# A change to a kernel

A Trainium2 kernel in raw Bass. Each change is traced through the code before it is run; then its result is given, and at the end why.

## The inputs

From the reference program:

~~~python
D_MODEL = 1024
BATCH = 1
SEQ = 1024
DEPTH = 1
CHUNK = 64
N_META = 16
Q_BLOCK = 128
NEG_INF = -1e30
RMS_EPS = 1e-6
ROPE_BASE = 10000.0
MLA_HEADS = 8
MLA_Q_LORA = 256
MLA_KV_LORA = 128
MLA_NOPE = 64
MLA_ROPE = 32
MLA_V = 64
DSA_HEADS = 8
DSA_HEAD_DIM = 64
IDX_HEADS = 8
IDX_DIM = 64
K_SEL_MAX = 256
REL_BUCKETS = 32
REL_MAX_DIST = 128
N_GROUPS = 4
EXPERTS_PER_GROUP = 8
N_EXPERTS = N_GROUPS * EXPERTS_PER_GROUP
TOP_K_EXPERTS = 2
D_EXPERT = 256
MOE_BLOCK = 128
IN_SPLITS = (
    MLA_Q_LORA,
    MLA_KV_LORA,
    MLA_ROPE,
    DSA_HEADS * DSA_HEAD_DIM,
    DSA_HEADS * DSA_HEAD_DIM,
    DSA_HEADS * DSA_HEAD_DIM,
    IDX_HEADS * IDX_DIM,
    IDX_DIM,
    IDX_HEADS,
    D_MODEL,
    D_MODEL,
)
IN_COLS = (MLA_Q_LORA + MLA_KV_LORA + MLA_ROPE + 3 * DSA_HEADS * DSA_HEAD_DIM
           + IDX_HEADS * IDX_DIM + IDX_DIM + IDX_HEADS + 2 * D_MODEL)
kernel_name = "hybrid_mla_dsa_hmoe_chunk_causal"
_drawn_inputs = setup_inputs
def setup_inputs(seed: int = 0) -> dict:
    key = jax.random.key(seed)
    ks = jax.random.split(key, 24)
    f32 = jnp.float32
    nrm = lambda k, shape, fan: jax.random.normal(k, shape, f32) * (fan ** -0.5)
    gain = lambda k, shape: 1.0 + 0.05 * jax.random.normal(k, shape, f32)
    H_A_OUT = MLA_HEADS * MLA_V
    H_B_OUT = DSA_HEADS * DSA_HEAD_DIM
    return {
        "x": jax.random.normal(ks[0], (BATCH, SEQ, D_MODEL), f32),
        "meta_tokens": jax.random.normal(ks[1], (N_META, D_MODEL), f32),
        "norm_mix_g": gain(ks[2], (DEPTH, D_MODEL)),
        "w_in": nrm(ks[3], (DEPTH, D_MODEL, IN_COLS), D_MODEL),
        "mla_cq_norm_g": gain(ks[4], (DEPTH, MLA_Q_LORA)),
        "mla_ckv_norm_g": gain(ks[5], (DEPTH, MLA_KV_LORA)),
        "w_mla_uq": nrm(ks[6], (DEPTH, MLA_Q_LORA, MLA_HEADS * (MLA_NOPE + MLA_ROPE)), MLA_Q_LORA),
        "w_mla_ukv": nrm(ks[7], (DEPTH, MLA_KV_LORA, MLA_HEADS * (MLA_NOPE + MLA_V)), MLA_KV_LORA),
        "w_branch_a": nrm(ks[8], (DEPTH, H_A_OUT, D_MODEL), H_A_OUT),
        "w_branch_b": nrm(ks[9], (DEPTH, H_B_OUT, D_MODEL), H_B_OUT),
        "w_out": nrm(ks[10], (DEPTH, D_MODEL, D_MODEL), D_MODEL),
        "rel_bias": 0.5 * jax.random.normal(ks[11], (REL_BUCKETS, DSA_HEADS), f32),
        "norm_ffn_g": gain(ks[12], (DEPTH, D_MODEL)),
        "w_router_group": nrm(ks[13], (DEPTH, D_MODEL, N_GROUPS), D_MODEL),
        "b_router_group": 0.01 * jax.random.normal(ks[14], (DEPTH, N_GROUPS), f32),
        "w_router_expert": nrm(ks[15], (DEPTH, D_MODEL, N_EXPERTS), D_MODEL),
        "b_router_expert": 0.01 * jax.random.normal(ks[16], (DEPTH, N_EXPERTS), f32),
        "w_exp_gate": nrm(ks[17], (DEPTH, N_EXPERTS, D_MODEL, D_EXPERT), D_MODEL),
        "w_exp_up": nrm(ks[18], (DEPTH, N_EXPERTS, D_MODEL, D_EXPERT), D_MODEL),
        "w_exp_down": nrm(ks[19], (DEPTH, N_EXPERTS, D_EXPERT, D_MODEL), D_EXPERT),
        "norm_final_g": gain(ks[20], (D_MODEL,)),
    }
def setup_inputs(seed=0):
    import zlib
    import numpy as np
    out = dict(_drawn_inputs(seed))
    spreads = {}
    factors = {'mla_cq_norm_g': 3.721,
     'mla_ckv_norm_g': 3.914,
     'b_router_group': 13.826,
     'b_router_expert': 13.754,
     'rel_bias': 3.605}
    for name, (base, spread) in spreads.items():
        noise = np.random.default_rng([zlib.crc32(name.encode()), seed]).standard_normal(out[name].shape)
        drawn = base * np.exp(spread * noise) if base else spread * noise
        out[name] = __import__('jax').numpy.asarray(drawn.astype(out[name].dtype))
    for name, factor in factors.items():
        out[name] = (out[name] * factor).astype(out[name].dtype)
    return out
~~~

## The kernel

This version passes the check below. Parts that the changes do not touch are left out, as marked.

~~~python
from contextlib import ExitStack
import numpy as np
import concourse.bass as bass
from concourse import mybir
ALU = mybir.AluOpType
ACT = mybir.ActivationFunctionType
AX = mybir.AxisListType
F32 = mybir.dt.float32
F32R = mybir.dt.float32r
BF16 = mybir.dt.bfloat16
I32 = mybir.dt.int32
P = 128
D = 1024
# ... lines 14 to 25 left out
NG, EPG, NE, FE = 4, 8, 32, 256
# ... lines 27 to 47 left out
    half = ROPE // 2
    inv = np.float32(10000.0) ** (-np.arange(half, dtype=np.float32) / np.float32(half))
    ang = np.arange(L, dtype=np.float32)[:, None] * inv[None, :].astype(np.float32)
    for at, table in ((K_COS, np.cos(ang)), (K_SIN, np.sin(ang))):
# ... lines 52 to 64 left out
def hybrid_layer(nc, a, out):
    ctx = ExitStack()
    with ctx:
        base = (nc.sbuf_base if isinstance(nc.sbuf_base, int) else nc.sbuf_base()) + 31 & ~31
        def at(name, shape, dt, off):
            return nc.alloc_sbuf_tensor_at(name, shape, dt, offset=base + off)
# ... lines 71 to 90 left out
        ps = ctx.enter_context(nc.psum_tensor("ps", [P, 8, 512], F32))
# ... lines 92 to 107 left out
        R_H, R_Q, R_K, R_V = 12288, 12288 + 33280, 12288 + 33280 + 32768, 12288 + 2 * 33280 + 32768
# ... lines 109 to 135 left out
        R_OT = small[0]
# ... lines 137 to 189 left out
        first = 1
# ... lines 191 to 273 left out
        with block() as blk:
            @blk.sync
            def _(sp):
# ... lines 277 to 287 left out
                sp.dma_start(gmixb[:, :], a["norm_mix_g"].to_broadcast([P, D])).then_inc(s_gb, 16)
# ... lines 289 to 488 left out
            def kv_copy(copy, u, n, done):
                kind, i, part = kv_jobs[n]
                bank = ps[:, 4 + n % 4, :]
                if kind == "k":
                    lo, hi = THIRD[part]
                    copy(KTa[0:NOPE, i + u, lo:hi], bank[NOPE * u:NOPE * (u + 1), 0:hi - lo]).then_inc(done, 1)
                elif n % 2 == u:
                    r = min(P, L - P * i)
                    copy(Va[0:r, i, :], bank[0:r, :]).then_inc(done, 1)
            @blk.scalar
            def _(act):
                def lead(p):
# ... lines 501 to 503 left out
                    act.copy(g_lead[p % 2][:, :, :], g_raw[p % 2][:, :, :]).then_inc(s_wh, 1)
                def rows_lead(b):
                    r = rows[b]
                    for half in range(2):
# ... lines 508 to 510 left out
                        act.copy(hHi[:, 4 * half:4 * half + 4, cols[b]:cols[b] + r], src).then_inc(s_hh, 1)
                def idx_out(n):
# ... lines 513 to 519 left out
                    else:
                        lo, hi = thirds[part]
                        act.copy(wiT[64:72, lo:hi], bank[64:72, 0:hi - lo]).then_inc(s_wp, 1)
                        for u in range(2):
                            act.copy(KiHi[64 * u:64 * (u + 1), lo:hi], bank[0:64, 0:hi - lo]).then_inc(s_ie, 1)
                def job_out(q, n):
# ... lines 526 to 534 left out
                    elif kind == "k":
                        act.copy(dst, src).then_inc(s_ge, 1)
                    else:
                        act.copy(stage[n % 4][0:hi - lo, 0:256], ps[0:hi - lo, item_bank(q), 0:256]).then_inc(s_ge, 1)
                    if n == first_job[p] + 1 and 3 <= p < NP - 1:
                        lead(p + 1)
                def latents_out(q, b):
# ... lines 542 to 546 left out
                    act.copy(lrn[b % 2][0:r, :], bank[:, 0:LR]).then_inc(s_lsq, 1)
# ... lines 548 to 552 left out
                    else:
                        act.copy(ss[0:r, 2 * b:2 * b + 1], con[0:r, 0:1]).then_inc(s_lsq, 1)
# ... lines 555 to 559 left out
                def latent_rows_out(q, b):
                    r, bank = rows[b], ps[:, item_bank(q), :]
                    act.wait_ge(s_gj, q + 1)
                    if b < NB:
                        for k in range(2):
                            act.activation(cqT[:, k, P * b:P * (b + 1)], bank[:, P * k:P * (k + 1)], ACT.Copy,
                                           scale=gcq[:, k:k + 1]).then_inc(s_lc, 1)
                    act.activation(ckvT[:, cols[b]:cols[b] + r], bank[:, 256:256 + r], ACT.Copy,
                                   scale=gckv[:, 0:1]).then_inc(s_lc, 1)
                    act.copy(krT[NOPE:QKD, cols[b]:cols[b] + r], bank[NOPE:QKD, 384:384 + r]).then_inc(s_ge, 1)
                for b in range(9):
# ... lines 571 to 575 left out
                    if b == 0:
                        act.wait_ge(s_relp, 3)
                        act.copy(relf[:, :], flat[0:H, 4 * 512:4 * 512 + REL]).then_inc(s_relc, 1)
# ... lines 579 to 588 left out
                act.copy(kw_lead[:, :, :], kw_raw[:, :, :]).then_inc(s_kwh, 1)
# ... lines 590 to 606 left out
                for q in range(EARLY, NI):
                    kind, n = items[q]
                    if kind == "job":
                        job_out(q, n)
                        if n == EARLY + 1:
                            act.wait_ge(s_lrw, 16)
                            act.copy(lr_lead[:, :, :], lr_raw[:, :, :]).then_inc(s_lrh, 1)
# ... lines 614 to 618 left out
                for k in range(2):
                    act.copy(KH[k][NOPE:QKD, :], krT[NOPE:QKD, :]).then_inc(s_h0, 1)
# ... lines 621 to 627 left out
                for n in range(len(kv_jobs)):
                    act.wait_ge(s_kv, n + 1)
                    kv_copy(act.copy, 0, n, s_kva)
                    if n == 2:
                        act.wait_ge(s_qea, NB)
                        act.copy(q_lead[0][0:QKD, :], QTa[0:QKD, 0, :]).then_inc(s_h0, 1)
                    if n == 4:
                        act.wait_ge(s_kva, 3)
                        act.copy(KH[0][0:NOPE, :], KTa[0:NOPE, 0, :]).then_inc(s_h0, 1)
            @blk.gpsimd
            def _(pool):
                def rest(p):
                    pool.wait_ge(s_wh, p + 1)
                    pool.tensor_tensor(g_rest[p % 2][:, :, :], g_raw[p % 2][:, :, :],
                                       g_lead[p % 2][:, :, :].bitcast(F32), ALU.subtract).then_inc(s_wl, 1)
# ... lines 643 to 690 left out
                pool.tensor_tensor(kw_rest[:, :, :], kw_raw[:, :, :], kw_lead[:, :, :].bitcast(F32),
                                   ALU.subtract).then_inc(s_kwl, 1)
                rest(4)
                pool.wait_ge(s_lrh, 1)
                pool.tensor_tensor(lr_rest[:, :, :], lr_raw[:, :, :], lr_lead[:, :, :].bitcast(F32),
                                   ALU.subtract).then_inc(s_lrl, 1)
# ... lines 697 to 707 left out
            def _(dve):
                def rows_rest(b):
                    r = rows[b]
                    for half in range(2):
# ... lines 712 to 715 left out
                        dve.tensor_tensor(hLo[:, own[0], own[1]], src, hHi[:, own[0], own[1]].bitcast(F32),
                                          ALU.subtract).then_inc(s_hl, 1)
                def rest(p):
                    dve.wait_ge(s_wh, p + 1)
                    dve.tensor_tensor(g_rest[p % 2][:, :, :], g_raw[p % 2][:, :, :],
                                      g_lead[p % 2][:, :, :].bitcast(F32), ALU.subtract).then_inc(s_wl, 1)
# ... lines 722 to 741 left out
                for n, (kind, p, t, part) in enumerate(idx_jobs):
                    bank = ps[:, 4 + n % 4, :]
                    dve.wait_ge(s_ie, 2 * (n + 1))
                    if kind == "q":
                        for u in range(2):
                            c, j = slice(512 * part, 512 * (part + 1)), 4 * p + 2 * t + u
                            lead = Qi2[64 * u:64 * (u + 1), j, c].bitcast(F32)
                            dve.tensor_tensor(Qi2[64 * (1 - u):64 * (2 - u), j, c],
                                              bank[64 * u:64 * (u + 1), :], lead, ALU.subtract).then_inc(s_il, 1)
                    else:
                        lo, hi = thirds[part]
                        for u in range(2):
                            dve.tensor_tensor(KiLo[64 * u:64 * (u + 1), lo:hi], bank[0:64, 0:hi - lo],
                                              KiHi[0:64, lo:hi].bitcast(F32), ALU.subtract).then_inc(s_il, 1)
# ... lines 756 to 837 left out
                for k in range(2):
                    dve.tensor_tensor(KL[k][NOPE:QKD, :], krT[NOPE:QKD, :], KH[k][NOPE:QKD, :].bitcast(F32),
                                      ALU.subtract).then_inc(s_h1, 1)
# ... lines 841 to 859 left out
                for n in range(len(kv_jobs)):
                    dve.wait_ge(s_kv, n + 1)
                    kv_copy(dve.tensor_copy, 1, n, s_kvd)
                    if n == 4:
                        dve.wait_ge(s_h0, 3)
                        dve.tensor_tensor(q_rest[0][0:QKD, :], QTa[0:QKD, 0, :], q_lead[0][0:QKD, :].bitcast(F32),
                                          ALU.subtract).then_inc(s_h1, 1)
                    if n == 7:
                        dve.wait_ge(s_h0, 4)
                        dve.tensor_tensor(KL[0][0:NOPE, :], KTa[0:NOPE, 0, :], KH[0][0:NOPE, :].bitcast(F32),
                                          ALU.subtract).then_inc(s_h1, 1)
# ... lines 871 to 892 left out
        s_qr, s_kr, s_vd, s_tb = ([sem(f"s_{nm}{k}") for k in range(2)] for nm in ("qr", "kr", "vd", "tb"))
# ... lines 894 to 912 left out
        for s in range(NSS + 2):
# ... lines 914 to 918 left out
            if s < NSS:
                ahead = {0: 4 * s + 5, 1: 4 * s + 6, 3: 4 * s + 7} if s % 2 == 0 else \
# ... lines 921 to 954 left out
        with block() as blk:
# ... lines 956 to 984 left out
            def _(pe):
# ... lines 986 to 1030 left out
                def turn(k):
                    kind, s, t = turns[k]
                    if kind == "p" and t == 0:
                        pe.wait_ge(s_ex, 4 * s + 4)
                        pe.wait_ge(s_z, 8 if s < 2 * H + 1 else 12)
                    if kind == "q":
                        pe.wait_ge(s_ot, s + 1)
                    if kind == "o":
                        pe.wait_ge(s_om, s + 1)
                    if before_on_bank[k] is not None:
                        emptied(before_on_bank[k])
                    if wide_before[k] is not None:
                        g = wide_before[k]
                        if sparse(g // 4):
                            pe.wait_ge(s_mx, g - 8 * H + 1)
                        else:
                            pe.wait_ge(s_ex, g + 1)
                    bank = bank_of(k)
                    for b in range(low(s, t) // P if kind == "p" else 0, 4):
                        dst = bank[:, P * b:P * (b + 1)]
                        if kind == "p":
                            mm = pe.transpose(dst, px(s, 4 * (s % 2) + b)[:, P * t:P * (t + 1)], ident)
                        elif kind == "q":
                            mm = pe.transpose(dst, oT[s % 2][:, P * b:P * (b + 1)], ident)
                        else:
                            mm = pe.transpose(dst, otok[s % 2][:, P * b:P * (b + 1)], ident)
                    mm.then_inc(s_t, 1)
# ... lines 1058 to 1080 left out
            def _(act):
# ... lines 1082 to 1094 left out
                for k in range(len(turns)):
                    kind, s, t = turns[k]
                    if kind == "p":
# ... lines 1098 to 1101 left out
                        act.copy(pH[n % RING][:, lo:512], bank_of(k)[:, lo:512]).then_inc(s_ld, 1)
                    for before in pv_after[k]:
# ... lines 1104 to 1109 left out
                        act.copy(oT[done % 2][:, :], ps[:, 7, :]).then_inc(s_ot, 1)
                    if kind == "o":
                        act.wait_ge(s_t, k + 1)
                        to, j = (ObT, s // 4 - 4) if sparse(s) else (OaT, s // 4)
                        act.copy(to[:, j, 512 * (s % 2):512 * (s % 2 + 1)], bank_of(k)).then_inc(s_oe, 1)
# ... lines 1115 to 1117 left out
            def _(dve):
# ... lines 1119 to 1150 left out
                for k in range(len(turns)):
# ... lines 1152 to 1154 left out
                    if kind == "p":
# ... lines 1156 to 1163 left out
                        dve.tensor_tensor(pL[n % RING][:, lo:512], bank_of(k)[:, lo:512],
                                          pH[n % RING][:, lo:512].bitcast(F32), ALU.subtract).then_inc(s_rs, 1)
# ... lines 1166 to 1174 left out
            def _(pool):
# ... lines 1176 to 1186 left out
                def values(hh):
# ... lines 1188 to 1198 left out
                    pool.tensor_tensor(to[:, 0:8, VD:2 * VD], raw[:, 0:8, :], to[:, 0:8, 0:VD].bitcast(F32),
                                       ALU.subtract).then_inc(s_vr, 1)
                    pool.tensor_tensor(to[0:META, 8, VD:2 * VD], raw[0:META, 8, :], to[0:META, 8, 0:VD].bitcast(F32),
                                       ALU.subtract).then_inc(s_vr, 1)
                def queries(hh):
                    k = hh % 2
                    if hh < H:
                        pool.tensor_copy(q_lead[k][0:QKD, :], QTa[0:QKD, hh, :]).then_inc(s_hl, 1)
                        pool.wait_ge(s_hl, 2 * hh - 1)
                        pool.tensor_tensor(q_rest[k][0:QKD, :], QTa[0:QKD, hh, :], q_lead[k][0:QKD, :].bitcast(F32),
                                           ALU.subtract).then_inc(s_hr, 1)
                    else:
# ... lines 1211 to 1213 left out
                        pool.tensor_tensor(QS[k][64:128, :], QR[k][64:128, :], QS[k][64:128, :].bitcast(F32),
                                           ALU.subtract).then_inc(s_hr, 1)
                        pool.wait_ge(s_hr, 2 * hh - 1)
                def keys(hh):
# ... lines 1218 to 1225 left out
                    pool.tensor_tensor(KL[k][0:rows_k, :], raw, KH[k][0:rows_k, :].bitcast(F32),
                                       ALU.subtract).then_inc(s_hr, 1)
# ... lines 1228 to 1255 left out
        def wo_leading(act, n):
            half, lo, hi = wo_part[n]
            act.copy(wo_lead[n][:, :, :], wo[half][:, :, lo:hi]).then_inc(s_ow, 1)
        def wo_remainder(dve, n):
            half, lo, hi = wo_part[n]
            dve.wait_ge(s_ow, n + 1)
            dve.tensor_tensor(wo_rest[half][:, :, lo:hi], wo[half][:, :, lo:hi],
                              wo_lead[n][:, :, :].bitcast(F32), ALU.subtract).then_inc(s_ol, 1)
# ... lines 1264 to 1291 left out
        with block() as blk:
            @blk.sync
            def _(sp):
# ... lines 1295 to 1319 left out
                sp.dma_start(gffn[:, :], a["norm_ffn_g"].to_broadcast([P, D])).then_inc(s_gf, 16)
# ... lines 1321 to 1394 left out
            def _(act):
                def weights_lead(m):
# ... lines 1397 to 1400 left out
                    act.copy(wb_lead[m % 2][:, :, :, :], wbr[m // 2 % 2][:, :, :, P * (m % 2):P * (m % 2 + 1)]
                             ).then_inc(s_bh, 1)
                def rows_lead(br, part, k):
                    c = slice(512 * part, 512 * (part + 1))
                    act.copy(o_lead[br][:, k:k + 2, c], (OaT, ObT)[br][:, k:k + 2, c]).then_inc(s_oh, 1)
                def turn(b):
                    act.wait_ge(s_t2, 2 * b + 1)
                    if b >= 2:
                        act.wait_ge(s_rp, b - 1)
                    act.copy(x2T[b % 2][:, 0:4, :], ps[:, 4, :].rearrange("p (k n) -> p k n", k=4)).then_inc(s_t2a, 1)
                def leading(b):
# ... lines 1412 to 1414 left out
                    act.copy(y_lead[b % 2][:, :, :], yT[:, :, P * b:P * (b + 1)]).then_inc(s_yh, 1)
# ... lines 1416 to 1431 left out
                for b in range(NB):
# ... lines 1433 to 1438 left out
                    turn(b)
            @blk.vector
            def _(dve):
                def weights_rest(m):
                    dve.wait_ge(s_bh, m + 1)
                    c = slice(P * (m % 2), P * (m % 2 + 1))
                    dve.tensor_tensor(wb_rest[m // 2 % 2][:, :, :, c], wbr[m // 2 % 2][:, :, :, c],
                                      wb_lead[m % 2][:, :, :, :].bitcast(F32), ALU.subtract).then_inc(s_bl, 1)
                def rows_rest(n):
# ... lines 1448 to 1450 left out
                    dve.tensor_tensor(o_rest[br][:, k:k + 2, c], (OaT, ObT)[br][:, k:k + 2, c],
                                      o_lead[br][:, k:k + 2, c].bitcast(F32), ALU.subtract).then_inc(s_ol2, 1)
# ... lines 1453 to 1462 left out
                def turn(b):
                    dve.wait_ge(s_t2, 2 * b + 2)
                    if b >= 2:
                        dve.wait_ge(s_rp, b - 1)
                    dve.tensor_copy(x2T[b % 2][:, 4:8, :],
                                    ps[:, 5, :].rearrange("p (k n) -> p k n", k=4)).then_inc(s_t2d, 1)
# ... lines 1469 to 1479 left out
                def remainder(b):
# ... lines 1481 to 1483 left out
                    dve.tensor_tensor(y_rest[b % 2][:, :, :], yT[:, :, P * b:P * (b + 1)],
                                      y_lead[b % 2][:, :, :].bitcast(F32), ALU.subtract).then_inc(s_yl, 1)
# ... lines 1486 to 1505 left out
                for b in range(NB):
# ... lines 1507 to 1517 left out
                    turn(b)
# ... lines 1519 to 1521 left out
            def _(pool):
# ... lines 1523 to 1528 left out
                for b in range(NB):
                    pool.wait_ge(s_s2, b + 1)
                    pool.tensor_scalar(var[:, b:b + 1], ss[:, b:b + 1], 1.0 / D, EPS, ALU.mult,
                                       ALU.add).then_inc(s_v2, 1)
                    pool.wait_ge(s_v2, b + 1)
                    pool.tensor_tensor(rstd[:, b:b + 1], var[:, b:b + 1], nhalf[:, b:b + 1],
                                       ALU.pow).then_inc(s_r2, 1)
# ... lines 1536 to 1542 stand in the diff
        wgu=[at(f"wgu{k}", [P, 2, KT, FE], F32, R_K + 24576 * k) for k in range(U)],
        wd=[at(f"wd{k}", [P, 2, D], F32, R_K + 24576 * k + 16384) for k in range(U)],
        iw=a["w_exp_gate"][0].rearrange("e (p k) f -> e p k f", k=KT),
        uw=a["w_exp_up"][0].rearrange("e (p k) f -> e p k f", k=KT),
        dw=a["w_exp_down"][0].rearrange("e (p k) d -> e p k d", k=2),
        WG=[sem(f"m_wg{u}") for u in range(U)],
        WD=[sem(f"m_wd{u}") for u in range(U)],
        end=R_K + 24576 * U)
def load_gate_up(sp, wts, n, u):
    for c, name in enumerate(("iw", "uw")):
        src = wts[name][n] if isinstance(n, int) else wts[name][bass.ds(n, 1)].rearrange("e p k f -> (e p) k f")
        sp.dma_start(wts["wgu"][u][:, c, :, :], src).then_inc(wts["WG"][u], 16)
def load_down(sp, wts, n, u):
    src = wts["dw"][n] if isinstance(n, int) else wts["dw"][bass.ds(n, 1)].rearrange("e p k d -> (e p) k d")
    sp.dma_start(wts["wd"][u][:, :, :], src).then_inc(wts["WD"][u], 16)
def moe_tables(nc, a, at, sem, block, ps, con, rl, upperb, onesb, R_H, R_K, wts, xn2_d, s_xos):
    EARLY, LATE, SMALL = 0, 1, 2
    home = [R_K + 2 * 24576, R_K + 3 * 24576, R_H + 9216]
# ... lines 1561 to 1581 left out
    both = t(EARLY, "r_both", NB, NE, dt=BF16)
# ... lines 1583 to 1606 left out
    keep = R_H
# ... lines 1608 to 1611 left out
    xs = [at(f"xs{k}", [P, D], F32, R_K + 24576 * U + 4096 * k) for k in range(U)]
    w_lead = [at(f"w_lead{k}", [P, 2, 2, FE], F32R, wts["end"] + 16384 + 4096 * k) for k in range(4)]
    s_rt, s_rx, s_rk, s_ab, s_sl, s_tt, s_xz = map(
        sem, ["s_rt", "s_rx", "s_rk", "s_ab", "s_sl", "s_tt", "s_xz"])
    wts["G"] = [sem(f"m_g{u}") for u in range(U)]
    wts["m_wl"] = sem("m_wl")
# ... lines 1618 to 1620 left out
    def loads(sp):
        for u in range(2):
            load_gate_up(sp, wts, u, u)
        for u in range(2):
            load_down(sp, wts, u, u)
        sp.wait_ge(wts["G"][1], 16)
        load_gate_up(sp, wts, 2, 2)
        load_down(sp, wts, 2, 2)
        sp.wait_ge(s_sl, 3)
        load_gate_up(sp, wts, 3, 3)
        load_down(sp, wts, 3, 3)
    def exponents(act):
# ... lines 1633 to 1635 left out
        act.wait_ge(wts["WG"][0], 32)
        for part in range(4):
            act.copy(w_lead[part][:, :, :, :], wts["wgu"][0][:, :, 2 * part:2 * part + 2, :]
                     ).then_inc(wts["m_wl"], 1)
    def gathers(pool):
# ... lines 1641 to 1646 left out
        for u in range(U):
            pool.indirect_dma_start(out=xs[u][:, :], out_offset=None, in_=xn2_d,
                                    in_offset=bass.IndirectOffsetOnAxis(ap=tok_i[:, u:u + 1], axis=0),
                                    bounds_check=T - 1, oob_is_err=False).then_inc(wts["G"][u], 16)
# ... lines 1651 to 1710 left out
    def choose(dve):
# ... lines 1712 to 1739 left out
        dve.tensor_tensor(e4[:, :, :], g, bc(gm[:, :].unsqueeze(2), NB, 4), ALU.subtract).then_inc(s_rx, 1)
        dve.tensor_tensor(dif[:, :], top[:, 1, :], top[:, 0, :], ALU.subtract).then_inc(s_rx, 1)
# ... lines 1742 to 1779 left out
    def weights(dve):
# ... lines 1781 to 1786 left out
        tt(dve, w_lo[:, :], w16, w_hi[:, :].bitcast(F32), ALU.subtract)
        linked(dve)
        for k, w in enumerate((w_hi, w_lo)):
# ... lines 1790 to 1794 left out
    def overflows(dve):
# ... lines 1796 to 1802 left out
        tt(dve, ovb[:, :], cumo[:, :], nov[:, :], ALU.subtract)
# ... lines 1804 to 1820 left out
        for k, w in enumerate((val[:, :], w_hi[:, :].bitcast(F32), w_lo[:, :].bitcast(F32))):
# ... lines 1822 to 1833 left out
        dve.wait_ge(s_sl, 3)
        tokens(dve, ps[:, 7, 0:NOV], slice(NE, NBLK))
        link(dve.tensor_copy(slot_w[:, NE:NBLK], ps[:, 7, NOV:2 * NOV]))
        linked(dve)
        tt(dve, slot_w[:, NE:NBLK], slot_w[:, NE:NBLK], ps[:, 7, 2 * NOV:3 * NOV], ALU.add)
        linked(dve)
    return dict(tok_i=tok_i, dst_i=dst_i, slot_w=slot_w, ov_e=ov_e, xs=xs, w_lead=w_lead, loads=loads,
# ... lines 1841 to 1847 stand in the diff
    ye = [at(f"ye{k}", [P, D], F32, R_H + 9216 + 4096 * k) for k in range(2)]
    xsT = [at(f"xsT{k}", [P, KT, P], F32, R_H + 17408 + 4096 * k) for k in range(2)]
    sg = at("sg", [P, FE], F32, R_H + 25600)
    hm = [at(f"hm{k}", [P, FE], F32, R_H + 26624 + 1024 * k) for k in range(2)]
    hmT = [at(f"hmT{k}", [P, 2, P], F32, R_H + 28672 + 1024 * k) for k in range(2)]
    tk = [at(f"tk{k}", [P, 1], I32, R_H + 704 + 32 * k) for k in range(U)]
    dk = [at(f"dk{k}", [P, 1], I32, R_H + 832 + 32 * k) for k in range(2)]
    wk = [at(f"wk{k}", [P, 1], F32, R_H + 896 + 32 * k) for k in range(2)]
# ... lines 1856 to 1864 stand in the diff
    with block() as blk:
        @blk.sync
        def _(sp):
            tabs["loads"](sp)
            sp.wait_ge(S["m_gp"], 4)
            load_gate_up(sp, wts, U, 0)
            with sp.Fori(1, NE // U - 1) as r:
                for u in range(U):
                    sp.wait_ge(S["m_gp"], r * (4 * U) + (4 * (u + 2) - 4 * U))
                    load_gate_up(sp, wts, r * U + (u + 1), (u + 1) % U)
                    sp.wait_ge(S["m_y"], r * U + (u + 1 - U))
                    load_down(sp, wts, r * U + u, u)
            for u in range(U):
                if u + 1 < U:
                    sp.wait_ge(S["m_gp"], 4 * (NE - 2 * U + u + 2))
                    load_gate_up(sp, wts, NE - U + u + 1, u + 1)
                sp.wait_ge(S["m_y"], NE - 2 * U + u + 1)
                load_down(sp, wts, NE - U + u, u)
        @blk.gpsimd
        def _(pool):
            tabs["gathers"](pool)
            def gather(n, r, u):
# ... lines 1887 to 1890 left out
                pool.sem_inc(S["m_ask"], 1)
# ... lines 1892 to 1894 left out
            def scatter(n, half, u, first):
                if not first:
                    pool.wait_ge(ST[u % 2], half * 16)
                pool.tensor_copy(dk[u % 2][:, :], dst_i[:, bass.ds(n, 1)]).then_inc(S["m_dk"], 1)
                pool.wait_ge(S["m_dk"], n + 1)
                pool.wait_ge(S["m_ya"], n + 1)
                pool.wait_ge(S["m_yd"], n + 1)
                pool.sem_inc(S["m_ask"], 1)
                pool.indirect_dma_start(out=ys_d, out_offset=bass.IndirectOffsetOnAxis(ap=dk[u % 2][:, 0:1], axis=0),
                                        in_=ye[u % 2][:, :], in_offset=None,
                                        bounds_check=2 * T - 1, oob_is_err=False).then_inc(ST[u % 2], 16)
# ... lines 1906 to 1914 left out
            for k in range(2):
                pool.wait_ge(ST[k], 16 * NE // 2)
# ... lines 1917 to 1925 left out
        def gate_up(pe, n, turn_n, u, first):
# ... lines 1927 to 1938 left out
        def hidden_T(pe, n, u, first):
            pe.wait_ge(S["m_h2"], n + 1)
            if not first:
                pe.wait_ge(S["m_ht"], n)
            for k in range(2):
                src = hm[u % 2][:, :].rearrange("p (c k) -> p k c", k=2)[:, k, :]
                mm = pe.transpose(ps[:, 4, P * k:P * (k + 1)], src, ident)
            mm.then_inc(S["m_th"], 1)
        def down(pe, n, turn_n, u, first):
            pe.wait_ge(WD[u], turn_n * 16 + 16)
            pe.wait_ge(S["m_ht"], n + 1)
# ... lines 1950 to 1959 stand in the diff
            def turn(n, r, u, first, up=True, ahead=True):
                if up:
                    gate_up(pe, n + 1, r + (u + 1) // U, (u + 1) % U, first)
                hidden_T(pe, n, u, first)
                if ahead:
                    xpose(pe, n + 2, r + (u + 2) // U, (u + 2) % U, False)
                down(pe, n, r, u, first)
# ... lines 1967 to 1971 left out
            for u in range(U):
                turn(u, 0, u, u == 0)
            with pe.Fori(1, NE // U - 1) as r:
                for u in range(U):
                    turn(r * U + u, r, u, False)
            for u in range(U):
                turn(NE - U + u, NE // U - 1, u, False, u < U - 1, u < U - 2)
        @blk.scalar
        def _(act):
            def lead(n, turn_n, u, part):
                if part == 0:
                    act.wait_ge(WG[u], turn_n * 32 + 32)
                act.wait_ge(S["m_gp"], n * 4 + (part - 3))
                act.copy(w_lead[part][:, :, :, :], wgu[u][:, :, 2 * part:2 * part + 2, :]).then_inc(S["m_wl"], 1)
            def front(n, u, first):
                for half in range(2):
                    act.wait_ge(S["m_tx"], n * 2 + (half + 1))
                    if not first:
                        act.wait_ge(S["m_gp"], n * 4 - 4)
                    act.copy(x_lead[u % 2][:, 4 * half:4 * half + 4, :],
                             ps[:, half, :].rearrange("p (k n) -> p k n", k=4)).then_inc(S["m_xa"], 1)
            def back(n, u, first):
                act.wait_ge(S["m_gp"], n * 4 + 4)
# ... lines 1995 to 2000 stand in the diff
                if not first:
# ... lines 2002 to 2016 stand in the diff
                lead(1, 0, 1, part)
# ... lines 2018 to 2029 stand in the diff
            def rest(n, u, part):
                dve.wait_ge(S["m_wl"], n * 4 + (part + 1))
                dve.tensor_tensor(w_rest[u][:, :, 2 * part:2 * part + 2, :], wgu[u][:, :, 2 * part:2 * part + 2, :],
                                  w_lead[part][:, :, :, :].bitcast(F32), ALU.subtract).then_inc(S["m_wr"], 1)
            def front(n, u):
                for half in range(2):
                    dve.wait_ge(S["m_xa"], n * 2 + (half + 1))
                    c = slice(4 * half, 4 * half + 4)
                    dve.tensor_tensor(x_rest[u % 2][:, c, :], ps[:, half, :].rearrange("p (k n) -> p k n", k=4),
                                      x_lead[u % 2][:, c, :].bitcast(F32), ALU.subtract).then_inc(S["m_xd"], 1)
            def hidden(n, u, first):
                dve.wait_ge(S["m_sg"], n + 1)
                if not first:
                    dve.wait_ge(S["m_th"], n - 1)
                dve.tensor_tensor(hm[u % 2][:, :], sg[:, :], ps[:, 2 + u % 2, 0:FE], ALU.mult).then_inc(S["m_h1"], 1)
                dve.wait_ge(S["m_h1"], n + 1)
                dve.tensor_tensor(hm[u % 2][:, :], hm[u % 2][:, :], ps[:, 2 + u % 2, FE:2 * FE],
                                  ALU.mult).then_inc(S["m_h2"], 1)
            def mid(n, u, first):
                dve.wait_ge(S["m_th"], n + 1)
                if not first:
# ... lines 2051 to 2068 stand in the diff
                mid(n, u, first)
                if ahead:
                    rest(n + 2, (u + 2) % U, 2)
                    front(n + 2, u)
# ... lines 2073 to 2079 stand in the diff
            rest(0, 0, 1)
            front(0, 0)
            rest(0, 0, 2)
            rest(0, 0, 3)
            tabs["slot_weights"](dve)
            tabs["overflows"](dve)
            for part in range(3):
                rest(1, 1, part)
            front(1, 1)
# ... lines 2089 to 2094 stand in the diff
                        rest(2, 2, part)
                    mid(0, 0, True)
                    rest(2, 2, 2)
# ... lines 2098 to 2112 stand in the diff
def overflow(nc, a, at, sem, block, ps, ident, xs, ye, xsT, sg, hm, hmT, tk, dk, wk, wts,
             tok_i, dst_i, slot_w, ov_e, xn2_d, ys_d):
    wgu, wd = wts["wgu"], wts["wd"]
    names = ["o_tk", "o_dk", "o_g", "o_tx", "o_x", "o_gu", "o_sg", "o_h1", "o_h2", "o_th", "o_ht",
             "o_y", "o_ye", "o_st", "o_wk", "o_done",
             "o_ask"]
    S = {n: sem(n) for n in names}
# ... lines 2120 to 2123 left out
    with block() as blk:
        @blk.sync
        def _(sp):
            with any_used(sp), sp.Fori(0, OVF) as b:
                with used(sp, b):
                    e = sp.value_load(ov_e[0:1, bass.ds(b, 1)], min_val=0, max_val=NE - 1)
                    sp.wait_ge(S["o_done"], b + 1)
                    load_gate_up(sp, wts, e, 0)
                    load_down(sp, wts, e, 0)
        @blk.gpsimd
        def _(pool):
            pool.sem_inc(S["o_done"], 1)
            with any_used(pool), pool.Fori(0, OVF) as b:
                with used(pool, b):
# ... lines 2138 to 2147 left out
                    pool.indirect_dma_start(out=ys_d,
                                            out_offset=bass.IndirectOffsetOnAxis(ap=dk[0][:, 0:1], axis=0),
                                            in_=ye[0][:, :], in_offset=None,
# ... lines 2151 to 2154 left out
        def _(pe):
            with any_used(pe), pe.Fori(0, OVF) as b:
                with used(pe, b):
# ... lines 2158 to 2162 left out
                    pe.wait_ge(wts["WG"][0], b * 32 + (NE // U + 1) * 32)
                    pe.wait_ge(wts["WD"][0], b * 16 + (NE // U + 1) * 16)
# ... lines 2165 to 2175 left out
                    for half in range(2):
                        for k in range(2):
                            mm = pe.matmul(ps[:, 5 + half, :], hmT[0][:, k, :],
                                           wd[0][:, k, 512 * half:512 * (half + 1)], start=(k == 0), stop=(k == 1))
# ... lines 2180 to 2187 left out
        def _(dve):
            with any_used(dve), dve.Fori(0, OVF) as b:
                with used(dve, b):
# ... lines 2191 to 2193 left out
                    dve.tensor_copy(wk[0][:, :], slot_w[:, bass.ds(b + NE, 1)]).then_inc(S["o_wk"], 1)
# ... lines 2195 to 2199 left out
                    dve.tensor_copy(hmT[0][:, :, :], ps[:, 4, 0:2 * P].rearrange("p (k n) -> p k n", k=2)
# ... lines 2201 to 2203 left out
                    dve.tensor_scalar(ye[0][:, :], ps[:, 5:7, :].rearrange("p h n -> p (h n)"), wk[0][:, 0:1],
                                      None, ALU.mult).then_inc(S["o_ye"], 1)
def final(nc, a, at, sem, block, h1, nhalf, ys_d, out, R_K, R_H, ss, var, rstd):
    ya = [at(f"fa{b}", [P, D], F32, R_K + 8192 * b) for b in range(NB)]
    yb = [at(f"fb{b}", [P, D], F32, R_K + 8192 * b + 4096) for b in range(NB)]
    gf = at("gfin", [P, D], F32, R_K + 65536)
    sq = at("fsq", [P, D], F32, R_K + 69632)
    fo = [at(f"fo{k}", [P, D], F32, R_K + 73728 + 4096 * k) for k in range(4)]
# ... lines 2212 to 2214 left out
    with block() as blk:
        @blk.sync
        def _(sp):
            for b in range(NB):
                for k, t in enumerate((ya, yb)):
                    sp.dma_start(t[b][:, :], ys_d[T * k + P * b:T * k + P * (b + 1), :]).then_inc(s_ls[b], 16)
                if b == 0:
                    sp.dma_start(gf[:, :], a["norm_final_g"].unsqueeze(0).to_broadcast([P, D])).then_inc(s_g, 16)
# ... lines 2223 to 2236 left out
        def _(pool):
            for b in range(NB):
                pool.wait_ge(s_sq, b + 1)
                pool.tensor_scalar(var[:, b:b + 1], ss[:, b:b + 1], 1.0 / D, EPS, ALU.mult, ALU.add).then_inc(s_v, 1)
# ... lines 2241 to 2276 left out
~~~

## The check

Each version is built for the chip and then run in the instruction-level simulator with its race detector on. The run must end, and the outputs must be finite and agree with the reference within bounds. A version can fail by a data race, a semaphore race, a deadlock, NaN or inf, wrong values, a read of memory that it has not written, or a refusal by the build. The simulator fills memory that was never written with NaN and refuses most reads of bytes that still belong to an earlier tile.

## Change 1, to the kernel above

~~~diff
--- before.py
+++ after.py
@@ -1536,7 +1536,7 @@
         wts = expert_weights(a, at, sem, R_K)
         tabs = moe_tables(nc, a, at, sem, block, ps, con, rl, upperb, onesb, R_H, R_K, wts, xn2_d, s_xos)
         experts(nc, a, at, sem, block, ps, flat, con, h1, nhalf, tabs, xn2_d, ys_d, out, R_H, R_K, ss, var, rstd,
-                wts)
+                wts, R_OT)
 U = 4
 def expert_weights(a, at, sem, R_K):
     return dict(
@@ -1841,7 +1841,7 @@
                 exponents=exponents, gathers=gathers, ranks=ranks, late_products=late_products, choose=choose,
                 weights=weights, overflows=overflows, slot_weights=slot_weights, late_tokens=late_tokens)
 def experts(nc, a, at, sem, block, ps, flat, con, h1, nhalf, tabs, xn2_d, ys_d, out, R_H, R_K, ss, var, rstd,
-            wts):
+            wts, R_OT):
     tok_i, dst_i, slot_w, ov_e = tabs["tok_i"], tabs["dst_i"], tabs["slot_w"], tabs["ov_e"]
     wgu, wd, WG, WD = wts["wgu"], wts["wd"], wts["WG"], wts["WD"]
     xs, w_lead = tabs["xs"], tabs["w_lead"]
@@ -1856,9 +1856,12 @@
     x_rest = [at(f"x_rest{k}", [P, KT, P], F32R, R_H + 1024 + 4096 * k) for k in range(2)]
     x_lead = [at(f"x_lead{k}", [P, KT, P], F32R, R_H + 17408 + 4096 * k) for k in range(2)]
     w_rest = [at(f"w_rest{u}", [P, 2, KT, FE], F32R, R_K + 24576 * u) for u in range(U)]
+    d_rest = [at(f"d_rest{u}", [P, 2, D], F32R, R_K + 24576 * u + 16384) for u in range(U)]
+    d_lead = at("d_lead", [P, 2, 512], F32R, R_OT)
+    h_lead, h_rest = (at(f"h_{nm}", [P, 2, P], F32R, R_H + 30720 + 1024 * k) for k, nm in enumerate(("lead", "rest")))
     ident = con[:, K_ID:K_ID + P]
     names = ["m_tk", "m_tx", "m_xa", "m_xd", "m_gp", "m_wr", "m_sg", "m_h1", "m_h2", "m_th", "m_ht",
-             "m_y", "m_ya", "m_yd", "m_st", "m_dk", "m_wk", "m_ask"]
+             "m_y", "m_ya", "m_yd", "m_st", "m_dk", "m_wk", "m_ask", "m_dl", "m_dr", "m_hl", "m_hr"]
     S = {n: sem(n) for n in names}
     S["m_wl"], G = wts["m_wl"], wts["G"]
     ST = [S["m_st"], sem("m_st1")]
@@ -1950,10 +1953,14 @@
             if not first:
                 pe.wait_ge(S["m_ya"], n)
                 pe.wait_ge(S["m_yd"], n)
-            for half in range(2):
-                for k in range(2):
-                    mm = pe.matmul(ps[:, 5 + half, :], hmT[u % 2][:, k, :], wd[u][:, k, 512 * half:512 * (half + 1)],
-                                   start=(k == 0), stop=(k == 1))
+            for k in range(2):
+                pe.matmul(ps[:, 6, :], hmT[u % 2][:, k, :], wd[u][:, k, 512:1024], start=(k == 0), stop=(k == 1))
+            pe.wait_ge(S["m_dr"], n + 1)
+            pe.wait_ge(S["m_hr"], n + 1)
+            for k in range(2):
+                pe.matmul(ps[:, 5, :], h_lead[:, k, :], d_lead[:, k, :], start=(k == 0), stop=False)
+                pe.matmul(ps[:, 5, :], h_lead[:, k, :], d_rest[u][:, k, 0:512], start=False, stop=False)
+                mm = pe.matmul(ps[:, 5, :], h_rest[:, k, :], d_lead[:, k, :], start=False, stop=(k == 1))
             mm.then_inc(S["m_y"], 1)
         @blk.tensor
         def _(pe):
@@ -1995,6 +2002,12 @@
                 if not first:
                     act.wait_ge(S["m_h2"], n)
                 act.activation(sg[:, :], ps[:, 2 + u % 2, 0:FE], ACT.Sigmoid).then_inc(S["m_sg"], 1)
+            def down_lead(n, turn_n, u):
+                act.wait_ge(WD[u], turn_n * 16 + 16)
+                act.copy(d_lead[:, :, :], wd[u][:, :, 0:512]).then_inc(S["m_dl"], 1)
+            def hidden_lead(n, u):
+                act.wait_ge(S["m_ht"], n + 1)
+                act.copy(h_lead[:, :, :], hmT[u % 2][:, :, :]).then_inc(S["m_hl"], 1)
             def result(n, half, u, first):
                 act.wait_ge(S["m_y"], n + 1)
                 act.wait_ge(S["m_wk"], n + 1)
@@ -2002,15 +2015,19 @@
                     act.wait_ge(ST[u % 2], half * 16)
                 act.activation(ye[u % 2][:, 0:512], ps[:, 5, :], ACT.Copy,
                                scale=wk[u % 2][:, 0:1]).then_inc(S["m_ya"], 1)
+                act.activation(ye[u % 2][:, 512:1024], ps[:, 6, :], ACT.Copy,
+                               scale=wk[u % 2][:, 0:1]).then_inc(S["m_yd"], 1)
             def turn(n, r, u, half, first, early, ahead=True):
                 if ahead:
                     for part in range(3):
                         lead(n + 2, r + (u + 2) // U, (u + 2) % U, part)
+                hidden_lead(n, u)
                 back(n + 1, u + 1, False)
                 if ahead:
                     front(n + 2, u, False)
                     lead(n + 2, r + (u + 2) // U, (u + 2) % U, 3)
                 result(n, half, u, first)
+                down_lead(n + 1, r + (u + 1) // U, (u + 1) % U)
             tabs["exponents"](act)
             front(0, 0, True)
             for part in range(3):
@@ -2018,12 +2035,14 @@
             front(1, 1, True)
             lead(1, 0, 1, 3)
             back(0, 0, True)
+            down_lead(0, 0, 0)
             for n in range(2):
                 turn(n, 0, n, 0, True, True)
             with act.Fori(0, (NE - 4) // 4) as r:
                 for u in range(4):
                     turn(r * 4 + (u + 2), r + (u + 2) // U, (u + 2) % U, r * 2 + (1 + u // 2), False, False)
-            turn(NE - 2, 0, 0, NE // 2 - 1, False, False, False)
+            turn(NE - 2, NE // U - 1, U - 2, NE // 2 - 1, False, False, False)
+            hidden_lead(NE - 1, 1)
             result(NE - 1, NE // 2 - 1, 1, False)
         @blk.vector
         def _(dve):
@@ -2051,18 +2070,18 @@
                     dve.wait_ge(S["m_y"], n - 1)
                 dve.tensor_copy(hmT[u % 2][:, :, :], ps[:, 4, 0:2 * P].rearrange("p (k n) -> p k n", k=2)
                                 ).then_inc(S["m_ht"], 1)
+                dve.wait_ge(S["m_hl"], n + 1)
+                dve.tensor_tensor(h_rest[:, :, :], hmT[u % 2][:, :, :], h_lead[:, :, :].bitcast(F32),
+                                  ALU.subtract).then_inc(S["m_hr"], 1)
                 if not first:
                     dve.wait_ge(S["m_ya"], n - 1)
                     dve.wait_ge(S["m_yd"], n - 1)
                 dve.tensor_copy(wk[u % 2][:, :], slot_w[:, bass.ds(n, 1)]).then_inc(S["m_wk"], 1)
-            def result(n, half, u, first):
-                dve.wait_ge(S["m_y"], n + 1)
-                dve.wait_ge(S["m_wk"], n + 1)
-                if not first:
-                    dve.wait_ge(ST[u % 2], half * 16)
-                dve.tensor_scalar(ye[u % 2][:, 512:1024], ps[:, 6, :], wk[u % 2][:, 0:1], None,
-                                  ALU.mult).then_inc(S["m_yd"], 1)
-            def turn(n, u, half, first, ahead=True):
+            def down_rest(n, u):
+                dve.wait_ge(S["m_dl"], n + 1)
+                dve.tensor_tensor(d_rest[u][:, :, 0:512], wd[u][:, :, 0:512], d_lead[:, :, :].bitcast(F32),
+                                  ALU.subtract).then_inc(S["m_dr"], 1)
+            def turn(n, u, first, ahead=True):
                 if ahead:
                     for part in range(2):
                         rest(n + 2, (u + 2) % U, part)
@@ -2073,7 +2092,7 @@
                 hidden(n + 1, u + 1, False)
                 if ahead:
                     rest(n + 2, (u + 2) % U, 3)
-                result(n, half, u, first)
+                down_rest(n + 1, (u + 1) % U)
             tabs["choose"](dve)
             tabs["weights"](dve)
             rest(0, 0, 0)
@@ -2089,6 +2108,7 @@
             rest(1, 1, 3)
             tabs["late_tokens"](dve)
             hidden(0, 0, True)
+            down_rest(0, 0)
             for n in range(2):
                 if n == 0:
                     for part in range(2):
@@ -2098,15 +2118,14 @@
                     front(2, 0)
                     hidden(1, 1, True)
                     rest(2, 2, 3)
-                    result(0, 0, 0, True)
+                    down_rest(1, 1)
                 else:
-                    turn(1, 1, 0, True)
+                    turn(1, 1, True)
             with dve.Fori(0, (NE - 4) // 4) as r:
                 for u in range(4):
-                    turn(r * 4 + (u + 2), (u + 2) % U, r * 2 + (1 + u // 2), False)
-            turn(NE - 2, 2, NE // 2 - 1, False, False)
+                    turn(r * 4 + (u + 2), (u + 2) % U, False)
+            turn(NE - 2, 2, False, False)
             mid(NE - 1, 1, False)
-            result(NE - 1, NE // 2 - 1, 1, False)
     overflow(nc, a, at, sem, block, ps, ident, xs, ye, xsT, sg, hm, hmT, tk, dk, wk, wts,
              tok_i, dst_i, slot_w, ov_e, xn2_d, ys_d)
     final(nc, a, at, sem, block, h1, nhalf, ys_d, out, R_K, R_H, ss, var, rstd)
~~~

### Trace

1. Hunks, in order.
 - Call and signature of `experts`: gain `R_OT`.
 - Buffers: `d_rest[u]` over the first bytes of `wd[u]`, `d_lead` (4096 B per partition at `R_OT`), `h_lead` and `h_rest` (1024 B each at R_H+30720 and R_H+31744). New semaphores: `m_dl`, `m_dr`, `m_hl`, `m_hr`.
 - PE `down`: bank 6 keeps plain fp32; bank 5 becomes six fp32r matmuls.
 - ACT: `down_lead`, `hidden_lead`, second half of `result` (bank 6, `m_yd`), new turn order, real slot numbers in the last turn.
 - DVE: `h_rest` inside `mid`; `result` removed; `down_rest` added in the prologue, turn 0, general turn and tail.

2. Addresses. `hmT` ends at R_H+28672+2048 = R_H+30720, where `h_lead` starts; `h_rest` ends at R_H+32768. R_Q is R_H+33280, so both stay below it. `dk`, `wk`, `tk`, `ye`, `xsT` and `x_rest`/`x_lead` all end at or below R_H+25600. The SMALL tables start at R_H+9216 and their extent is left out. The first write of `h_lead` waits `m_ht` 1, which DVE gives in `mid(0)`, after `choose`, `weights`, `slot_weights`, `overflows` and `late_tokens` on its own queue.
 `R_OT = small[0]` is set in `hybrid_layer`, so the name exists at the call; `at` takes an offset. Which live tensors lie at that offset is in left-out lines. The printed lines show no other tensor there.

3. Does `d_rest[u]` fall on the right columns? `wd[u]` is at R_K+24576u+16384 with shape `[P, 2, D]`, and `d_rest[u]` has the same offset and shape. `down_rest` reads and writes `[:, :, 0:512]` at identical bytes element by element. PE's plain matmul reads `wd[u][:, k, 512:1024]`, the other columns, so it may run beside the DVE write. In-place equality is not the shifted overlap that the Trainium skill's VectorE page warns of, and a two-tensor op cannot enter a 2-port mode there. Closed.

4. Operand rules. `act.copy` into `d_lead` and `h_lead` reads SBUF and writes F32R. DVE subtracts two SBUF inputs, both starting at partition 0. The fp32r matmuls take F32R on both sides: `h_lead`/`h_rest` stationary with 128 columns, `d_lead`/`d_rest` moving with 512, into one bank. `ye[:, 512:1024]` now comes from ACT reading bank 6 with a `[P,1]` scale. All are legal.

5. Accumulation in bank 5. k=0: start True, then False, False; k=1: False, False, then stop. Only the first matmul clears the bits, as the Trainium skill's PSUM page asks. Bank 6 is its own group, finished before bank 5 begins. The sum is lead·lead + lead·rest + rest·lead, leaving out only rest·rest, a second-order term. `mm` is the final bank-5 matmul, and the TensorE page states that matmuls complete in program order, so `m_y` covers bank 6 also.

6. Is single-buffered `d_lead` overwritten too early? ACT writes d_lead(n+1) after `result(n)`, which waits `m_y` n+1. PE gave that after all of `down(n)`, and `down(n)` had waited `m_dr` n+1, so DVE's read in `down_rest(n)` is over too. With n=0: `m_y` 1 requires `m_dr` 1. Both readers are covered.

7. Is single-buffered `h_lead` safe? `hidden_lead(n)` comes after `result(n-1)`, which waited `m_y` n. PE's reads for n-1 are done, and `down(n-1)` had waited `m_hr` n, so DVE's read is done. For `h_rest(n)`, DVE's own `m_y` wait in `mid` is only n-1. Could PE still read h_rest(n-1)? At the end of its preceding turn DVE passed `down_rest(n)`, which waits `m_dl` n+1; ACT increments that after having seen `m_y` n. For n=1 this is `down_rest(1, 1)` in the special turn 0. The chain is explicit.

8. `hmT` within DVE: the copy increments `m_ht`; ACT waits n+1, copies, gives `m_hl`; DVE waits that before the subtract, so its own write has completed. `mid(n+2)` overwrites the same half after `m_y` n+1, which stands behind `m_hl` and `m_hr` of n. Closed.

9. The removed DVE `result` took waits on `m_y`, `m_wk` and `ST`. ACT's `result` has all three before its first activation, and the second follows on the same queue. `m_yd` is now incremented by ACT only, once per n, 32 in all. PE's `down` waits `m_ya` n and `m_yd` n before reusing banks 5 and 6; `mid` waits both at n-1 before rewriting `wk[u % 2]`; `scatter` waits both at n+1. No reader loses cover.

10. Counts and slots. ACT prologue: `down_lead(0,0,0)`, then turns 0 and 1 give (1,0,1) and (2,0,2). Loop, r=3, u=1: n=15, slot 3, turn 3, so `down_lead(16, 4, 0)` waits WD[0] ≥ 80, the fifth load. r=3, u=3: n=17, turn 4, slot 1, then (18,4,2). Last trip, r=6, u=3: n=29, slot 1, turn 7, then (30,7,2). The tail turn now passes `NE // U - 1` and `U - 2`, so `down_lead(31, 7, 3)` waits 128, the eighth load. The old 0, 0 would have been wrong; the diff changed them. `back(31, 3)` keeps bank parity 1. DVE calls are `down_rest` 0, 1, 2, then 3..30, then 31: 32 in order. `mid(31)` meets `hidden_lead(31, 1)`.

11. Deadlock at turn 0? PE: `gate_up(1)`, `hidden_T(0)`, `xpose(2)`, `down(0)`. ACT: `lead(2)` parts 0 to 2 wait `m_gp` 5, 6, 7 from `gate_up(1)`, whose `rest(1, 1, 3)` DVE has already passed. DVE: rest 0 and 1, then `mid(0)`, giving `m_ht` 1 and waiting `m_hl` 1. ACT's next item is `hidden_lead(0)`, which needs only `m_ht` 1. If `back(1)` came first it would need only `m_gp` 8, so neither blocks. Then `back(1)` frees DVE's `hidden(1)`; ACT `front(2)` frees DVE `front`. `down(0)` needs `m_dr` 1 (DVE prologue) and `m_hr` 1 (`mid(0)`), both past. `result(0)`, `down_lead(1)`, `down_rest(1)` follow.

12. Middle and end for cycles. DVE's turn n now stops at `m_dl` n+2, behind ACT `result(n)`, behind `m_y` n+1; the old DVE `result(n)` stopped at the same `m_y`. `down_lead(n+1)` needs `load_down(n+1)`, which sync issues after `m_gp` 4(n-1) and `m_y` n-2, long past. Tail: PE `hidden_T(31)` needs `m_h2` 32 from DVE `hidden(31)`; DVE then `down_rest(31)`, `mid(31)`; ACT `hidden_lead(31)`; PE `down(31)`; ACT `result(31)`. It ends.

13. Reload of `wd`: sync's wait on `m_y` for the slot's last expert stands behind `m_dr`, and so behind ACT's read and DVE's write. `overflow` reloads both halves of `wd[0]` before use and the increments of WD are unchanged, so its constant (NE // U + 1) * 16 still holds. Four more semaphores are asked for; the total in use cannot be formed from the printed lines.

14. Weighing. No fault is found in order, counts, banks or arithmetic. The riskiest new access is the single-buffered `d_lead`, closed by `act.wait_ge(S["m_y"], n + 1)` in `result` together with `pe.wait_ge(S["m_dr"], n + 1)`. What remains open is what else lives at `R_OT` and the semaphore total, both out of sight. The forecast is a pass.

Verdict before the run: it passes the check (chance of passing: 80 in 100).

### Result

The version passed the check. It also gave the right result on a Trainium2 chip.

## Why change 1 passed

A near version failed with a data race:

~~~text
PsumBankConflict: PSUM bank conflict (core 0): Activation READ(ps) and the earlier DVE READ(ps) both use PSUM bank 4, partitions 0-31, and nothing orders them: the earlier instruction is DVE instruction #1372 and engine Activation is only synchronized with DVE instructions through #1368.
Prior Instruction I-14601 : DVE TensorCopy wait:S[m_th]>=1 out=[dt.float32@hmT0_12781_set:[[256, 128], [1, 256]]] in=[dt.float32@ps_set+2048:[[4096, 128], [1, 256]]]  update:S[m_ht]++1
Current Instruction I-14127 : ACT TensorCopy wait:S[m_th]>=1 out=[dt.float32r@h_lead_12804_set:[[256, 128], [1, 256]]] in=[dt.float32@ps_set+2048:[[4096, 128], [1, 256]]]  update:S[m_hl]++1
~~~

From that version to this one:

~~~diff
--- before.py
+++ after.py
@@ -2006,7 +2006,7 @@
                 act.wait_ge(WD[u], turn_n * 16 + 16)
                 act.copy(d_lead[:, :, :], wd[u][:, :, 0:512]).then_inc(S["m_dl"], 1)
-            def hidden_lead(n):
-                act.wait_ge(S["m_th"], n + 1)
-                act.copy(h_lead[:, :, :], ps[:, 4, 0:2 * P].rearrange("p (k n) -> p k n", k=2)).then_inc(S["m_hl"], 1)
+            def hidden_lead(n, u):
+                act.wait_ge(S["m_ht"], n + 1)
+                act.copy(h_lead[:, :, :], hmT[u % 2][:, :, :]).then_inc(S["m_hl"], 1)
             def result(n, half, u, first):
                 act.wait_ge(S["m_y"], n + 1)
@@ -2022,5 +2022,5 @@
                     for part in range(3):
                         lead(n + 2, r + (u + 2) // U, (u + 2) % U, part)
-                hidden_lead(n)
+                hidden_lead(n, u)
                 back(n + 1, u + 1, False)
                 if ahead:
@@ -2043,5 +2043,5 @@
                     turn(r * 4 + (u + 2), r + (u + 2) // U, (u + 2) % U, r * 2 + (1 + u // 2), False, False)
             turn(NE - 2, NE // U - 1, U - 2, NE // 2 - 1, False, False, False)
-            hidden_lead(NE - 1)
+            hidden_lead(NE - 1, 1)
             result(NE - 1, NE // 2 - 1, 1, False)
         @blk.vector
@@ -2072,6 +2072,6 @@
                                 ).then_inc(S["m_ht"], 1)
                 dve.wait_ge(S["m_hl"], n + 1)
-                dve.tensor_tensor(h_rest[:, :, :], ps[:, 4, 0:2 * P].rearrange("p (k n) -> p k n", k=2),
-                                  h_lead[:, :, :].bitcast(F32), ALU.subtract).then_inc(S["m_hr"], 1)
+                dve.tensor_tensor(h_rest[:, :, :], hmT[u % 2][:, :, :], h_lead[:, :, :].bitcast(F32),
+                                  ALU.subtract).then_inc(S["m_hr"], 1)
                 if not first:
                     dve.wait_ge(S["m_ya"], n - 1)
~~~

The place most easily broken is the hand-off of the transposed hidden block from DVE to ACT. In `mid`, DVE copies PSUM bank 4 into `hmT` and increments `m_ht`. `hidden_lead` now opens with `act.wait_ge(S["m_ht"], n + 1)` and copies `hmT[u % 2]`, which is SBUF, so ACT no longer touches bank 4 here and starts only after DVE's copy has completed. DVE then waits `m_hl` at n + 1 before subtracting, again from `hmT`.

In the near version ACT waited only `m_th`, the same PE increment that released DVE. The message names that pair: DVE's TensorCopy into `hmT0` and ACT's into `h_lead`, both `wait:S[m_th]>=1`, both reading `ps_set+2048`, bank 4. Both are reads, yet the rule holds: two engines may not use one bank and quadrant at once. It comes from the PSUM skill page, which counts reads against reads, and the message applies it.

The reuse of the single `h_lead` is kept by `act.wait_ge(S["m_y"], n + 1)` in `result`, which precedes the next `hidden_lead`, together with `pe.wait_ge(S["m_hr"], n + 1)` in `down`.

The trace in hindsight. The forecast was right. Step 8 decided it: copy, `m_ht`, ACT copy, `m_hl`, subtract. It closes the near version's fault, though without naming bank 4 as the risk.

Step 2 is true as far as it goes: "`dk`, `wk`, `tk`, `ye`, `xsT` and `x_rest`/`x_lead` all end at or below R_H+25600". From the printed offsets, `x_rest[1]` ends at R_H+9216, `ye[1]` at R_H+17408 and `xsT`/`x_lead` at R_H+25600, so that much recounts. What it omits is `sg` and `hm`, which fill R_H+25600 to R_H+28672 and also stay below `h_lead`; the quoted words stand. Two smaller statements are false. Step 11 says that `back(1)` "would need only `m_gp` 8", but it is called with `first` False and so also has `act.wait_ge(S["m_h2"], n)`; `hidden(0)` in DVE's prologue has already given that increment, so the conclusion stands. Step 1 puts `d_rest[u]` "over the first bytes of `wd[u]`", but with the same offset and shape it covers all of `wd[u]`, as step 3 says.

Steps 2 and 13 rested on left-out lines: other users of `R_OT`, the SMALL extent and the semaphore total. The pass settles these for the simulator and build; the stated chip run gave the right result.

To carry over. When a second engine is given a PSUM value that another engine already evacuates, check that its read waits on that evacuation or takes the SBUF copy, because two reads of one bank and quadrant also conflict.
